# A change to a kernel

A Trainium2 kernel in raw Bass. Each change is traced through the code before it is run; then its result is given, and at the end why.

## The inputs

From the reference program:

~~~python
D_MODEL = 1024
BATCH = 1
SEQ = 1024
DEPTH = 1
DEC_BATCH = 8
DEC_SEQ = 8
PAST_LEN = 1024
PAGE_SIZE = 128
N_HEADS = 8
HEAD_DIM = 64
V_DIM = 2 * HEAD_DIM
QK_WIDTH = N_HEADS * 2 * HEAD_DIM
ATTN_WIDTH = N_HEADS * V_DIM
POOL_WINDOWS = (2, 4, 8, 16)
N_POOL_GROUPS = len(POOL_WINDOWS)
POOL_WIDTH = 1024
POOL_GROUP = POOL_WIDTH // N_POOL_GROUPS
POOL_BUF = max(POOL_WINDOWS) - 1
D_FF = 2816
CONV_W = 3
FFN_BUF = CONV_W - 1
Q_BLOCK = 128
EPS = 1e-6
NEG = -1e30
IN_WIDTH = 2 * QK_WIDTH + ATTN_WIDTH + POOL_WIDTH + 2 * D_MODEL
SPLITS = (QK_WIDTH, 2 * QK_WIDTH, 2 * QK_WIDTH + ATTN_WIDTH,
          2 * QK_WIDTH + ATTN_WIDTH + POOL_WIDTH,
          2 * QK_WIDTH + ATTN_WIDTH + POOL_WIDTH + D_MODEL)
kernel_name = "diffattn_pool_gated_hybrid_step"
~~~

The reference program's inputs, by name, type and shape:

~~~text
x_prompt: float32 [1, 1024, 1024]
x_sample: float32 [8, 8, 1024]
cache_k: float32 [1, 80, 128, 8, 128]
cache_v: float32 [1, 80, 128, 8, 128]
state_pool: float32 [1, 8, 15, 1024]
state_ffn_conv: float32 [1, 8, 2, 5632]
page_table: int32 [8, 8]
norm_mix: float32 [1, 1024]
w_in: float32 [1, 1024, 6144]
q_norm: float32 [1, 2, 64]
k_norm: float32 [1, 2, 64]
lambda_q1: float32 [1, 64]
lambda_k1: float32 [1, 64]
lambda_q2: float32 [1, 64]
lambda_k2: float32 [1, 64]
head_norm: float32 [1, 8, 128]
w_pool: float32 [1, 4, 256, 256]
pool_scale: float32 [1, 4, 256]
w_attn_branch: float32 [1, 1024, 1024]
w_pool_branch: float32 [1, 1024, 1024]
w_out: float32 [1, 1024, 1024]
norm_ffn: float32 [1, 1024]
w_up: float32 [1, 1024, 5632]
conv_w: float32 [1, 3, 5632]
conv_b: float32 [1, 5632]
w_down: float32 [1, 2816, 1024]
~~~

## The kernel

This version passes the check below. Parts that the changes do not touch are left out, as marked.

~~~python
from contextlib import ExitStack
import concourse.bass as bass
from concourse import mybir
F32 = mybir.dt.float32
F32R = mybir.dt.float32r
I32 = mybir.dt.int32
ALU = mybir.AluOpType
ACT = mybir.ActivationFunctionType
AX = mybir.AxisListType
P = 128
EPS = 1e-6
NEG = -1e30
# ... lines 13 to 19 left out
):
    D = x_prompt.shape[2]
    KT = D // P
    SEQ = x_prompt.shape[1]
# ... lines 24 to 26 left out
    QT = SEQ // P
    TT = QT + 1
# ... lines 29 to 37 left out
    FT = FF2 // 2 // P
    SCALE = HD ** -0.5
    assert (D, SEQ, NH, VD, PAGE, NSAMP, QT) == (NH * VD, QT * P, 8, P, P, 64, 8)
# ... lines 41 to 43 left out
    def rows(t):
        return P if t < QT else NSAMP
# ... lines 46 to 62 left out
    class Region:
        def __init__(self, start, end):
            self.at, self.end = start, end
        def __call__(self, name, shape, dt=F32):
# ... lines 67 to 71 left out
            assert self.at <= self.end, (name, self.at - self.end)
# ... lines 73 to 113 left out
    osb = r("osb", [P, QT, VD])
# ... lines 115 to 124 left out
    with ctx:
        PS = ctx.enter_context(nc.psum_tensor("PS", [P, 8, 512], F32))
        scores_ps = PS[:, 0:4, :].rearrange("p (c b) n -> p c (b n)", c=2)
        PJ, B_PT, B_O = 4, 6, 7
# ... lines 129 to 191 left out
        def pe_norm_transposes(e, t):
            e.wait_ge(xn_x, t + 1)
            for half in range(2):
                bank = 2 * (t % 2) + half
                if t >= 2:
                    e.wait_ge(lo_x, 2 * (t - 2) + half + 1)
                for j in range(4):
                    kt = 4 * half + j
                    ins = e.transpose(PS[:, bank, j * P:j * P + rows(t)],
# ... lines 201 to 203 left out
        def pe_project(e, n, slot, s, between, first=False):
            if s == 0 and not first:
                e.wait_ge(w_tail, n * 3 + 3)
            e.wait_ge(pj_free, n * TT + s + 1)
            bank = PJ + (slot + s) % 2
            for kt in range(KT):
                if kt in between:
                    between[kt]()
                if first and kt in (0, 3, 6):
# ... lines 213 to 217 left out
                out = PS[0:rows(s), bank, 0:3 * VD]
# ... lines 219 to 239 left out
        def pe_scores(e, h, slot, s):
            if s == 0:
                e.wait_ge(b7_free, FIRST_USES + h * USES_PER)
            e.wait_ge(exp_done, h * QT + s + 1)
# ... lines 244 to 251 left out
        def pe_probs_transpose(e, h, s, g):
            if g == 0:
                e.wait_ge(p_ready, h * QT + s + 1)
            use = h * PT_AT[QT] + PT_AT[s] + g
# ... lines 256 to 261 left out
        def pe_values(e, h, slot, s, use_o):
            e.wait_ge(b7_free, use_o)
            for kt in range(s + 1):
                g = kt // 4
                use = h * PT_AT[QT] + PT_AT[s] + g
# ... lines 267 to 271 left out
        def pe_head(e, h, slot, proj):
            for s in range(TT):
                if s < QT:
# ... lines 275 to 293 left out
                elif s == QT:
# ... lines 295 to 307 left out
        def pe_phase1(e):
            e.wait_ge(consts, 1)
            pe_norm_transposes(e, 0)
            for s in range(TT):
# ... lines 312 to 314 left out
                pe_project(e, 0, 0, s, {}, first=s == 0)
# ... lines 316 to 323 left out
        def act_split_w(e, m, slot, piece):
            a, b = SPLITS[piece]
            if isinstance(m, int) and m == 0:
# ... lines 327 to 329 left out
            e.activation(w_hi[slot][:, a:b, :, :], w_raw[:, a:b, :, :], ACT.Copy).then_inc(w_head, 1)
        def act_evac_projection(e, n, slot, s, stored):
# ... lines 332 to 334 left out
            e.activation(raw[slot][0:rows(s), s, :], PS[0:rows(s), PJ + (slot + s) % 2, 0:3 * VD],
                         ACT.Copy).then_inc(pj_free, 1)
        def act_evac_qk(e, n, slot, g, use, parts=(0, 1)):
            for part in parts:
# ... lines 339 to 341 left out
                if g < 2:
                    e.activation(dst[slot][:, 3 * g * P:3 * g * P + w], PS[:, B_O, 0:w],
                                 ACT.Copy).then_inc(b7_free, 1)
                else:
                    e.activation(dst_s[:, bass.ds(n, 1), :], PS[:, B_O, 2 * P:w].unsqueeze(1), ACT.Copy)
                    e.activation(dst[slot][:, 3 * g * P:3 * g * P + w], PS[:, B_O, 0:w],
                                 ACT.Copy).then_inc(b7_free, 1)
        def act_evac_probs(e, h, s, g):
            use = h * PT_AT[QT] + PT_AT[s] + g
            e.wait_ge(pt_full, use + 1)
            w = min(4, s + 1 - 4 * g) * P
            e.activation(PTs[(PT_AT[s] + g) % 2][:, 0:w], PS[:, B_PT, 0:w], ACT.Copy).then_inc(pt_free, 1)
        def act_exp(e, h, s):
            e.wait_ge(negm_ready, h * QT + s + 1)
# ... lines 356 to 361 left out
        def act_head(e, h, slot, proj, split, stored):
            for s in range(TT):
# ... lines 364 to 368 left out
                if proj and s == QT:
# ... lines 370 to 373 left out
                if group and proj and s < QT:
# ... lines 375 to 377 left out
                if s < QT:
                    act_exp(e, h, s)
                if group and proj and s < QT:
# ... lines 381 to 383 left out
                if proj and s < QT:
                    act_evac_projection(e, h + 1, 1 - slot, s, stored)
                if s >= 1:
# ... lines 387 to 390 left out
                    e.activation(osb[:, s - 1, :], PS[:, B_O, 0:VD], ACT.Copy).then_inc(b7_free, 1)
# ... lines 392 to 398 left out
        def act_phase1(e):
# ... lines 400 to 405 left out
            for t in range(TT):
                for half in range(2):
                    e.wait_ge(tr_x, 2 * t + half + 1)
                    e.activation(act_hi[:, 4 * half:4 * half + 4, t * P:t * P + rows(t)],
                                 PS[:, 2 * (t % 2) + half, :].rearrange("p (a b) -> p a b", b=P)[:, :, 0:rows(t)],
                                 ACT.Copy).then_inc(hi_x, 1)
# ... lines 412 to 434 left out
        def dve_tail_x(e, t):
            for half in range(2):
                e.wait_ge(hi_x, 2 * t + half + 1)
                src = PS[:, 2 * (t % 2) + half, :].rearrange("p (a b) -> p a b", b=P)[:, :, 0:rows(t)]
                e.tensor_tensor(act_lo[:, 4 * half:4 * half + 4, t * P:t * P + rows(t)], src,
                                act_hi[:, 4 * half:4 * half + 4, t * P:t * P + rows(t)].bitcast(F32),
                                ALU.subtract).then_inc(lo_x, 1)
# ... lines 442 to 452 left out
        def dve_max(e, step, h, s):
            e.wait_ge(s_full, h * QT + s + 1)
# ... lines 455 to 459 left out
        def dve_probs(e, step, h, s):
            e.wait_ge(exp_done, h * QT + s + 2)
# ... lines 462 to 468 left out
        def dve_head(e, step, h, slot, proj):
            for s in range(TT):
                if s >= 1:
                    dve_probs(e, step, h, s - 1)
                if s < QT:
# ... lines 474 to 482 left out
        DVE_HEAD = 4 * QT + 3
        def dve_phase1(e, step):
            e.memset(sst[:, :, :], 1.0).then_inc(sst_set, 1)
            for slot in range(2):
                step(e.memset(raw[slot][NSAMP:P, QT, :], 0.0))
# ... lines 488 to 503 left out
            step(e.tensor_tensor(neglam[:, :], lam_s[:, 3:4], lam_s[:, 2:3], ALU.subtract))
# ... lines 505 to 535 left out
        def pool_split_w(e, m, slot, piece):
            a, b = SPLITS[piece]
            e.wait_ge(w_head, m * 3 + piece + 1)
            e.tensor_tensor(w_lo[slot][:, a:b, :, :], w_raw[:, a:b, :, :],
                            w_hi[slot][:, a:b, :, :].bitcast(F32), ALU.subtract).then_inc(w_tail, 1)
# ... lines 541 to 611 left out
        def sp_store_kv(e, h, slot):
            e.wait_ge(gained_qk, h * 3 + 3)
            for dst_p, dst_s, x in ((k_prompt, k_sample, 1), (v_prompt, v_sample, 2)):
                e.dma_start(dst_p[0, 0][:, bass.ds(h, 1), :].rearrange("(t p) a d -> p t (a d)", p=P),
                            raw[slot][:, 0:QT, x * VD:(x + 1) * VD]).then_inc(kv_st[slot], 16)
                e.dma_start(dst_s[0][:, :, bass.ds(h, 1), :].rearrange("b q a d -> (b q) (a d)"),
                            raw[slot][0:NSAMP, QT, x * VD:(x + 1) * VD]).then_inc(kv_st[slot], 16)
        def sp_load_x(e, t):
            if t >= 3:
                e.wait_ge(tr_x, 2 * (t - 3) + 2)
            src = x_prompt[0, t * P:(t + 1) * P, :] if t < QT else x_sample.rearrange("b q d -> (b q) d")
            e.dma_start(xt[t % 3][0:rows(t), :], src).then_inc(x_ld[t % 3], 16)
        def sp_phase1(e):
# ... lines 625 to 641 left out
            for i, v in enumerate((lambda_q1, lambda_q2, lambda_k1, lambda_k2)):
# ... lines 643 to 691 left out
        PTS_GROUPS = [list(range(NPG)), [NPG]]
# ... lines 693 to 730 left out
        def pe_pages(e, b, par):
            e.wait_ge(pick_done, b + 1)
            def transposed(g):
                e.wait_ge(pts_copied, b * 2 + 1)
                for i, j in enumerate(PTS_GROUPS[g]):
# ... lines 736 to 741 left out
            for g in range(2):
                e.wait_ge(pts_copied, b * 2 + g + 2)
                for i, j in enumerate(PTS_GROUPS[g]):
# ... lines 745 to 756 left out
        def for_sequences(e, first, both, last):
            first(0, 0)
# ... lines 759 to 762 left out
            last(NB - 1, 1)
# ... lines 764 to 772 left out
        def act_keys(e, b, par, store=None):
            for idx in range(KT_PER):
# ... lines 775 to 781 left out
                e.activation(ktp[idx % 4][:, :], PS[:, B_KT + idx % 2, :], ACT.Copy).then_inc(kt_copied, 1)
# ... lines 783 to 787 left out
        def act_pages(e, b, par):
            e.wait_ge(os_st[par], (b - par) * (8 * NH) + 1)
            e.wait_ge(os_full, b + 2)
            e.activation(os_sb[par][:, :], PS[:, B_OS, 0:2 * VD], ACT.Copy).then_inc(os_copied, 1)
# ... lines 792 to 828 left out
        def dve_pages(e, b):
            for g, pages in enumerate(PTS_GROUPS):
# ... lines 831 to 886 left out
        def after_first(j):
            return not (isinstance(j, int) and j == 0)
# ... lines 889 to 903 left out
        N_U, N_GP, N_GA, N_PL, N_PB, N_AB, N_UP = 0, KT, 2 * KT, 3 * KT, 4 * KT, 5 * KT, 6 * KT
# ... lines 905 to 907 left out
        fw_hi, fw_lo, fw_at = [], [], []
        for i in range(2):
            fw_at.append(r.at)
            fw_hi.append(r(f"fw_hi{i}", [P, KT, P], F32R))
            fw_lo.append(r(f"fw_lo{i}", [P, KT, P], F32R))
# ... lines 913 to 977 left out
        def fm_done(e, n):
            e.wait_ge(fm_full, n + 3)
# ... lines 980 to 987 left out
        def fm_load(e, n, src, also_wait=None):
            if not (isinstance(n, int) and n == 0):
# ... lines 990 to 993 left out
        def fm_head(e, n, slot, kts=KT):
            e.wait_ge(fw_ld, n * 16 + 16)
            fm_done(e, n - 2)
            e.activation(fw_hi[slot][:, 0:kts, :], fw_raw[:, 0:kts, :], ACT.Copy).then_inc(fw_head, 1)
        def fm_tail(e, n, slot, kts=KT):
            e.wait_ge(fw_head, n + 1)
            e.tensor_tensor(fw_lo[slot][:, 0:kts, :], fw_raw[:, 0:kts, :],
                            fw_hi[slot][:, 0:kts, :].bitcast(F32), ALU.subtract).then_inc(fw_tail, 1)
        def pe_fm_tile(e, n, slot, hi, lo, k0=0, kts=KT, ready=None):
            e.wait_ge(fw_tail, n + 1)
            e.wait_ge(fm_free, n + 1)
            for kt in range(kts):
                if ready is not None:
                    e.wait_ge(ready, k0 + kt + 1)
                for w, x, first, last in ((fw_hi, hi, True, False), (fw_hi, lo, False, False), (fw_lo, hi, False, True)):
                    for c, (c0, cw) in enumerate(CHUNKS):
                        ins = e.matmul(PS[:, 3 * slot + c, 0:cw], w[slot][:, kt, :],
                                       x[:, k0 + kt, c0:c0 + cw],
                                       start=first and kt == 0, stop=last and kt == kts - 1)
            ins.then_inc(fm_full, 1)
        def pe_fm_tile_by_chunk(e, n, slot, hi, lo, before_chunk):
            e.wait_ge(fw_tail, n + 1)
            e.wait_ge(fm_free, n + 1)
            for c, (c0, cw) in enumerate(CHUNKS):
                before_chunk(c)
                for kt in range(KT):
                    for w, x, first, last in ((fw_hi, hi, True, False), (fw_hi, lo, False, False), (fw_lo, hi, False, True)):
                        ins = e.matmul(PS[:, 3 * slot + c, 0:cw], w[slot][:, kt, :], x[:, kt, c0:c0 + cw],
                                       start=first and kt == 0, stop=last and kt == KT - 1)
# ... lines 1023 to 1027 left out
        def o_index(idx):
            return QT if idx == 0 else idx - 1
# ... lines 1030 to 1089 left out
        def act_phase3(e):
            phase2_over(e)
            e.wait_ge(prep_full, 1)
            for m in range(KT):
# ... lines 1094 to 1104 left out
                e.activation(samples[:, :, 0:BUF], PS[:, 6, 0:NB * BUF].rearrange("p (b x) -> p b x", b=NB),
                             ACT.Copy).then_inc(pre_copied, 1)
                fm_done(e, n)
                b = 3 * (m % 2)
                e.activation(ext[:, BUF:BUF + 2 * CW].rearrange("p (a b) -> p a b", a=2), PS[:, b:b + 2, 0:CW], ACT.Copy)
                e.activation(ext[:, BUF + 2 * CW:BUF + SEQ], PS[:, b + 2, 0:SEQ - 2 * CW], ACT.Copy).then_inc(u_ready, 1)
                e.activation(samples[:, :, BUF:BUF + NS],
                             PS[:, b + 2, SEQ - 2 * CW:TOK - 2 * CW].rearrange("p (b x) -> p b x", b=NB),
                             ACT.Copy).then_inc(fm_free, 1)
                if m:
                    act_u_rows(e, m - 1)
            def gate(dst):
                def body(n, m, slot):
                    fm_head(e, n + 1, 1 - slot)
                    fm_done(e, n)
# ... lines 1120 to 1132 left out
            fm_done(e, N_PL - 1)
# ... lines 1134 to 1136 left out
            for kt in range(4):
                e.activation(act_hi[:, kt, :], dT[:, kt, :], ACT.Copy).then_inc(d_head, 1)
            for g in range(NG):
                n = N_PL + 2 * g
                fm_head(e, n + 1, 1, 2)
                if g < NG - 2:
                    for kt in (2 * g + 4, 2 * g + 5):
                        e.activation(act_hi[:, kt, :], dT[:, kt, :], ACT.Copy).then_inc(d_head, 1)
                for k in range(2):
                    m = 2 * g + k
                    fm_done(e, n + k)
                    for ps, lo, hi in fm_parts(k):
                        ins = e.activation(cols(dT[:, m, :], lo, hi), ps, ACT.Copy,
# ... lines 1150 to 1153 left out
                for k in range(2):
                    m = 2 * g + k
                    e.wait_ge(fm_free, n + k + 3)
                    e.activation(act_hi[:, m, :], dT[:, m, :], ACT.Copy).then_inc(po_head, 1)
            pairs(e, N_PB, lambda n, m, slot: fm_head(e, n + 1, 1 - slot))
            e.wait_ge(ot_done, 2 * TT)
            fm_done(e, N_AB - 1)
            for kt in range(KT):
                e.activation(act_hi[:, kt, :], oT[:, kt, :], ACT.Copy).then_inc(o_head, 1)
            def merged_head(n, m, slot):
                fm_head(e, n + 1, 1 - slot)
                e.wait_ge(m_sum, m + 1)
                e.activation(flat(m_hi, m), flat(sig_a, m), ACT.Copy).then_inc(m_head, 1)
# ... lines 1167 to 1169 left out
            merged_head(N_UP - 2, KT - 2, 0)
            fm_head(e, N_UP, 0)
            fm_done(e, N_UP - 1)
# ... lines 1173 to 1175 left out
            e.activation(m_hi[:, KT - 1, :], sig_a[:, KT - 1, :], ACT.Copy).then_inc(m_head, 1)
        def act_u_rows(e, m):
            e.wait_ge(ur_full, m + 1)
            e.activation(u_rows[:, m * P:(m + 1) * P], PS[0:NSAMP + BUF, 7, 0:P], ACT.Copy).then_inc(ur_copied, 1)
        def dve_pool_tile(e, step, m):
# ... lines 1181 to 1190 left out
            e.scalar_tensor_tensor(out=dT[:, m, 0:SEQ], in0=s[:, BUF:BUF + SEQ], scalar=1.0 / win,
                                   in1=ext[:, BUF:BUF + SEQ], op0=ALU.mult, op1=ALU.subtract)
            v = s[:, BUF + SEQ:UE].rearrange("p (b x) -> p b x", b=NB)
            x = ext[:, BUF + SEQ:UE].rearrange("p (b x) -> p b x", b=NB)
            step(e.scalar_tensor_tensor(out=dT[:, m, SEQ:TOK].rearrange("p (b x) -> p b x", b=NB),
                                        in0=v[:, :, BUF:BUF + NS], scalar=1.0 / win, in1=x[:, :, BUF:BUF + NS],
                                        op0=ALU.mult, op1=ALU.subtract))
            w = win - 1
            step(e.tensor_tensor(dT[:, m, 0:w], s[:, BUF:BUF + w], inv_cnt[:, 0:w], ALU.mult))
            e.tensor_tensor(dT[:, m, 0:w], dT[:, m, 0:w], ext[:, BUF:BUF + w], ALU.subtract).then_inc(d_done, 1)
        def dve_normalize_o(e, step, idx, n_rows=P):
# ... lines 1202 to 1215 left out
        def dve_phase3(e, step):
# ... lines 1217 to 1228 left out
            for g in range(NG):
# ... lines 1230 to 1232 left out
                for k in range(2):
                    m = 2 * g + k
                    e.wait_ge(po_head, m + 1)
                    e.tensor_tensor(act_lo[:, m, :], dT[:, m, :], act_hi[:, m, :].bitcast(F32),
                                    ALU.subtract).then_inc(po_tail, 1)
# ... lines 1238 to 1240 left out
            with e.Fori(0, KT // 2) as i:
                step.n = n0 + i * 2
                for slot in range(2):
                    m = i * 2 + slot
                    dve_normalize_o(e, step, m + 1)
                    fm_done(e, N_PB + m)
# ... lines 1247 to 1252 left out
            for kt in range(KT):
                e.wait_ge(o_head, kt + 1)
                e.tensor_tensor(act_lo[:, kt, :], oT[:, kt, :], act_hi[:, kt, :].bitcast(F32),
                                ALU.subtract).then_inc(o_tail, 1)
            def merge(m, slot, between=lambda kt: None):
                fm_done(e, N_AB + m)
# ... lines 1259 to 1262 left out
                between(0)
                e.wait_ge(fm_free, N_AB + m + 3)
                e.tensor_tensor(flat(sig_a, m), flat(sig_a, m), flat(sig_p, m), ALU.add).then_inc(m_sum, 1)
                between(1)
                e.wait_ge(m_head, m + 1)
                e.tensor_tensor(flat(m_lo, m), flat(sig_a, m), flat(m_hi, m).bitcast(F32),
                                ALU.subtract).then_inc(m_tail, 1)
# ... lines 1270 to 1274 left out
        def dve_d_tail(e, kt):
            e.wait_ge(d_head, kt + 1)
            e.tensor_tensor(act_lo[:, kt, :], dT[:, kt, :], act_hi[:, kt, :].bitcast(F32),
                            ALU.subtract).then_inc(d_tail, 1)
# ... lines 1279 to 1335 left out
        def sp_phase3(e):
# ... lines 1337 to 1365 left out
            fm_load(e, N_UP, matrix_cols(w_up)(0))
# ... lines 1367 to 1388 left out
        def pe_phase4(e):
            for t in range(TT):
                if t < 2:
                    e.wait_ge(fm_free, N_UP + 1 + t)
                if t >= 2:
                    e.wait_ge(x1_done, t - 1)
                for kt in range(KT):
# ... lines 1396 to 1400 left out
                    for a, w, first, last in ((m_h, wo_hi, True, False), (m_h, wo_lo, False, False), (m_l, wo_hi, False, True)):
                        for half in range(2):
                            ins = e.matmul(PS[0:rows(t), 2 * (t % 2) + half, :], a, w[:, kt, half * 512:(half + 1) * 512],
                                           start=first and kt == 0, stop=last and kt == KT - 1)
# ... lines 1405 to 1421 left out
        def act_wo_head(e, kt):
# ... lines 1423 to 1425 left out
            e.activation(wo_hi[:, kt, :], wo_raw[:, kt, :], ACT.Copy).then_inc(wo_head, 1)
        def dve_wo_tail(e, kt):
            e.wait_ge(wo_head, kt + 1)
            e.tensor_tensor(wo_lo[:, kt, :], wo_raw[:, kt, :], wo_hi[:, kt, :].bitcast(F32),
                            ALU.subtract).then_inc(wo_tail, 1)
        def act_phase4(e):
            for kt in range(2, KT):
                act_wo_head(e, kt)
            for t in range(TT + 1):
# ... lines 1435 to 1440 left out
                if t:
                    for half in range(2):
                        e.wait_ge(tr_h, 2 * (t - 1) + half + 1)
                        ps, hi, _ = h_half(t - 1, half)
                        e.activation(hi, ps, ACT.Copy).then_inc(hi_h, 1)
        def dve_phase4(e, step):
            for kt in range(2, KT):
                dve_wo_tail(e, kt)
            e.wait_ge(x1_ld, 16 * TT)
            e.wait_ge(gain_h_ld, 16)
            for t in range(TT):
                e.wait_ge(wo_full, t + 1)
                if t == QT:
                    e.memset(x1[NSAMP:P, t, :], 0.0)
                v = x1[0:rows(t), t, :].rearrange("p (a b) -> p a b", a=2)
                e.tensor_tensor(v, v, PS[0:rows(t), 2 * (t % 2):2 * (t % 2) + 2, :], ALU.add).then_inc(x1_done, 1)
                if t:
                    dve_h_tail(e, t - 1)
                e.wait_ge(rstd_h, t + 1)
                e.scalar_tensor_tensor(out=xn[0:rows(t), :], in0=x1[0:rows(t), t, :], scalar=rst[0:rows(t), t % 4, 0:1],
                                       in1=gain_h[0:rows(t), :], op0=ALU.mult, op1=ALU.mult).then_inc(xn_h, 1)
            dve_h_tail(e, TT - 1)
        def dve_h_tail(e, t):
            for half in range(2):
                e.wait_ge(hi_h, 2 * t + half + 1)
                ps, hi, lo = h_half(t, half)
                e.tensor_tensor(lo, ps, hi.bitcast(F32), ALU.subtract).then_inc(lo_h, 1)
        def pool_phase4(e, step):
            for t in range(TT):
                e.wait_ge(sumsq_h, t + 1)
                pool_rstd(e, step, rst[:, t % 4, 0:1], sst[:, t % 4, 0:1], 1, D).then_inc(rstd_h, 1)
        def sp_phase4(e):
            for t in range(TT):
                e.wait_ge(wo_tail, min(t, KT - 1) + 1)
                src = x_prompt[0, t * P:(t + 1) * P, :] if t < QT else x_sample.rearrange("b q d -> (b q) d")
                e.dma_start(x1[0:rows(t), t, :], src).then_inc(x1_ld, 16)
                if t == 0:
                    e.dma_start(gain_h[:, :], norm_ffn[0:1, :].to_broadcast([P, D])).then_inc(gain_h_ld, 16)
        UNITS = FT // 2
        FE = 2 + SEQ + NB * (2 + NS)
        FC = FE - 2
        r = Region(R1, X0)
        f_hi = [r(f"f_hi{i}", [P, TOK + NSAMP], F32R) for i in range(4)]
        f_lo = [r(f"f_lo{i}", [P, SEQ], F32R) for i in range(4)]
        f_ext = [r(f"f_ext{i}", [P, FE]) for i in range(2)]
        f_c = [r(f"f_c{i}", [P, FE]) for i in range(2)]
        wd_hi = [r(f"wd_hi{i}", [P, D], F32R) for i in range(2)]
        wd_lo = [r(f"wd_lo{i}", [P, D], F32R) for i in range(2)]
        r = Region(R3 + fit(TT, D), STREAM)
        wd_raw = r("wd_raw", [P, D])
        y_part = wd_raw
        st_rows = r("st_rows", [2 + 2 * NB, 4 * P])
        DOWN_USES = 2 * TT + 2
        f_zeros = sem("f_zeros")
        ext_ready = sem("ext_ready")
        conv_done = sem("conv_done")
        st_copied = sem("st_copied")
        silu_done = sem("silu_done")
        prod_ready = sem("prod_ready")
        f_head = sem("f_head")
        f_tail = sem("f_tail")
        wd_ld = sem("wd_ld")
        wd_head = sem("wd_head")
        wd_tail = sem("wd_tail")
        dn_full = sem("dn_full")
        dn_free = sem("dn_free")
        st_st = sem("st_st")
        y_st = sem("y_st")
        y_upper = sem("y_upper")
        y_added = sem("y_added")
        def each_unit(e, body, last):
            body(0, 0, False)
            with e.Fori(0, (UNITS - 3) // 2) as i:
                body(i * 2 + 1, 1, False)
                body(i * 2 + 2, 0, False)
            body(UNITS - 2, 1, False)
            body(UNITS - 1, 0, True)
            last(UNITS, 1)
        def samples(tile, rows_):
            return tile[:, 2 + SEQ:FE].rearrange("p (b x) -> p b x", b=NB)[:, :, rows_]
        def down_tile(u):
            i, half = divmod(u, 2)
            return (i - 1) % TT, half
        def down_uses(j):
# ... lines 1525 to 1530 stand in the diff
            for u, (what, t, half) in enumerate(down_uses(j)):
                use = j * DOWN_USES + u
                e.wait_ge(dn_free, use + 1)
                bank = 6 + u % 2
                if what == "states":
                    for k in range(2):
                        ins = e.transpose(PS[0:2 + 2 * NB, bank, k * P:(k + 1) * P], st_col[par][:, 2 * t + k, :], ident[:, :])
                else:
                    if not waited:
                        e.wait_ge(f_tail, 2 * j + 2)
                        e.wait_ge(wd_tail, 2 * j + 2)
# ... lines 1542 to 1552 stand in the diff
            def before_chunk(c):
                if c == 0:
                    e.wait_ge(lo_h, 2 * 6)
                    e.wait_ge(x1_done, TT)
                elif c == 1:
                    pe_h_transposes(e, TT - 1)
                else:
                    e.wait_ge(lo_h, 2 * TT)
            def unit(j, par, end):
                for q in range(4):
                    if q == 0 and not after_first(j):
# ... lines 1564 to 1570 stand in the diff
            e.wait_ge(prod_ready, 2 * j + k + 1)
            i = 2 * par + k
            e.activation(f_hi[i][:, 0:SEQ], f_c[1][:, 0:SEQ], ACT.Copy)
            e.activation(f_hi[i][:, SEQ:TOK].rearrange("p (b x) -> p b x", b=NB), samples(f_c[1], slice(0, NS)),
                         ACT.Copy).then_inc(f_head, 1)
        def act_phase5(e):
            e.wait_ge(f_zeros, 1)
            def unit(j, par, end):
                for q in range(4):
                    x = 4 * j + q
                    n = N_UP + x
                    if q < 3 or not end:
                        fm_head(e, n + 1, (q + 1) % 2)
                    if q == 0 and after_first(j):
                        act_f_head(e, j - 1, 1 - par, 1)
                    if q == 2:
                        act_f_head(e, j, par, 0)
# ... lines 1588 to 1594 stand in the diff
                        e.activation(wd_hi[k][:, :], wd_raw[:, :], ACT.Copy).then_inc(wd_head, 1)
                    if after_first(j) or q >= 2:
                        e.wait_ge(conv_done, x - 1)
                    fm_done(e, n)
                    ext, b = f_ext[q % 2], 3 * (q % 2)
                    e.activation(ext[:, 2:2 + 2 * CW].rearrange("p (a b) -> p a b", a=2), PS[:, b:b + 2, 0:CW], ACT.Copy)
                    e.activation(ext[:, 2 + 2 * CW:2 + SEQ], PS[:, b + 2, 0:SEQ - 2 * CW], ACT.Copy)
                    e.activation(samples(ext, slice(2, 2 + NS)),
                                 PS[:, b + 2, SEQ - 2 * CW:TOK - 2 * CW].rearrange("p (b x) -> p b x", b=NB),
                                 ACT.Copy).then_inc(fm_free, 1)
                    a = (q % 2) * FT + 2 * j + q // 2
# ... lines 1606 to 1616 stand in the diff
            e.tensor_copy(dst[:, 0:2], f_ext[q % 2][:, SEQ:SEQ + 2])
            e.tensor_copy(dst[:, 2:2 + 2 * NB].rearrange("p (b r) -> p b r", b=NB),
                          samples(f_ext[q % 2], slice(NS, NS + 2))).then_inc(st_copied, 1)
            a = (q % 2) * FT + 2 * j + q // 2
# ... lines 1621 to 1641 stand in the diff
                    if t == 0 and after_first(j):
                        e.wait_ge(st_st, 32 * j + 1)
                    ins = e.tensor_copy(st_rows[:, t * 2 * P:(t + 1) * 2 * P], PS[0:2 + 2 * NB, bank, 0:2 * P])
                else:
                    v = x1[:, t, half * 512:(half + 1) * 512]
                    ins = e.tensor_tensor(v, v, PS[:, bank, :], ALU.add)
                ins.then_inc(dn_free, 1)
                if u == 5 and isinstance(j, int) and j == UNITS - 1:
                    e.wait_ge(y_upper, 1)
                    e.tensor_tensor(x1[0:NSAMP, QT, :], x1[0:NSAMP, QT, :], y_part[0:NSAMP, :], ALU.add).then_inc(y_added, 1)
        def dve_phase5(e, step):
            e.sem_inc(dn_free, 2)
# ... lines 1654 to 1665 stand in the diff
            step(e.memset(f_ext[0][:, 0:2], 0.0))
            e.memset(f_ext[1][:, 0:2], 0.0).then_inc(f_zeros, 1)
            def unit(j, par, end):
                for q in range(4):
                    x = 4 * j + q
                    if q < 3 or not end:
# ... lines 1672 to 1679 stand in the diff
            e.wait_ge(dn_free, j * DOWN_USES + (4 if isinstance(j, int) and j == UNITS - 1 else 2 + DOWN_USES))
        def sp_store_states(e, j):
            src = st_rows[:, :].rearrange("p (v x) -> p v x", v=2)
            e.dma_start(ffn_prompt[0, 0].rearrange("r (v x) -> r v x", v=2)[:, :, bass.ds(j * 2 * P, 2 * P)],
                        src[0:2, :, :]).then_inc(st_st, 16)
            e.dma_start(ffn_sample[0].rearrange("b r (v x) -> (b r) v x", v=2)[:, :, bass.ds(j * 2 * P, 2 * P)],
                        src[2:2 + 2 * NB, :, :]).then_inc(st_st, 16)
        def sp_load_down(e, kt):
            if after_first(kt):
                e.wait_ge(wd_tail, kt)
            e.dma_start(wd_raw[:, :], w_down[0, bass.ds(kt * P, P), :]).then_inc(wd_ld, 16)
        def sp_phase5(e):
            def unit(j, par, end):
                for q in range(4):
                    k = q + 1
                    c = 2 * j * P + (k // 2) * P + (FT * P if k % 2 else 0)
                    if q < 3 or not end:
                        fm_load(e, N_UP + 4 * j + k, w_up_cols(c),
                                (lambda: sp_wait_states(e, j - 1)) if q == 2 and after_first(j) else None)
                    if q == 1 and not after_first(j):
                        e.wait_ge(tr_h, 2 * TT)
                    if q == 2 and after_first(j):
                        sp_store_states(e, j - 1)
                    if q >= 1 and q < 3:
                        sp_load_down(e, 2 * j + q - 1)
            each_unit(e, unit, lambda j, par: (sp_wait_states(e, j - 1), sp_store_states(e, j - 1)))
            for t in range(TT):
                if t < QT:
                    e.wait_ge(dn_free, (UNITS - 1) * DOWN_USES + 2 + 6 + 2 * t)
                else:
                    e.wait_ge(y_added, 1)
                dst = y_prompt[0, t * P:(t + 1) * P, :] if t < QT else y_sample.rearrange("b q d -> (b q) d")
                e.dma_start(dst, x1[0:rows(t), t, :]).then_inc(y_st, 16)
            e.wait_ge(y_st, 16 * TT)
            e.wait_ge(st_st, 32 * UNITS + 1)
        block = ctx.enter_context(nc.Block())
        @block.sync
        def _(e):
            sp_phase1(e)
            sp_phase2(e)
            sp_phase3(e)
            sp_phase4(e)
            sp_phase5(e)
        @block.gpsimd
        def _(e):
            step = Step(e, pool_step)
            pool_constants(e, step)
            pool_phase1(e, step)
            pool_phase2(e, step)
            pool_phase3(e, step)
            pool_phase4(e, step)
            pool_phase5(e, step)
        @block.scalar
        def _(e):
            act_phase1(e)
            act_phase2(e)
            act_phase3(e)
            act_phase4(e)
            act_phase5(e)
        @block.vector
        def _(e):
            step = Step(e, dve_step)
            dve_phase1(e, step)
            dve_phase2(e, step)
            dve_phase3(e, step)
            dve_phase4(e, step)
            dve_phase5(e, step)
        @block.tensor
        def _(e):
            pe_phase1(e)
            pe_phase2(e)
            pe_phase3(e)
            pe_phase4(e)
            pe_phase5(e)
_INS = ['x_prompt', 'x_sample', 'cache_k', 'cache_v', 'state_pool', 'state_ffn_conv', 'page_table',
        'norm_mix', 'w_in', 'q_norm', 'k_norm', 'lambda_q1', 'lambda_k1', 'lambda_q2', 'lambda_k2',
        'head_norm', 'w_pool', 'pool_scale', 'w_attn_branch', 'w_pool_branch', 'w_out', 'norm_ffn',
        'w_up', 'conv_w', 'conv_b', 'w_down']
def kernel(**inputs):
    import numpy as _np
    import concourse.bacc as _bacc
    from concourse import mybir as _mybir
    from concourse.bass_utils import run_bass_kernel_spmd as _run
    shape = {n: inputs[n].shape for n in _INS}
    _, seq, d = shape['x_prompt']
    nb, ns, _ = shape['x_sample']
    heads, vd = shape['cache_k'][3:]
    buf, pool_w = shape['state_pool'][2:]
    conv_rows, ff2 = shape['state_ffn_conv'][2:]
    outs = [(1, seq, d), (nb, ns, d), (1, 1, seq, heads, vd), (1, 1, seq, heads, vd),
            (1, 1, buf, pool_w), (1, 1, conv_rows, ff2), (1, nb, ns, heads, vd), (1, nb, ns, heads, vd),
            (1, nb, buf, pool_w), (1, nb, conv_rows, ff2)]
    nc = _bacc.Bacc("TRN2", target_bir_lowering=False, num_devices=1)
    arrays, args = {}, []
    for name in _INS:
        a = _np.ascontiguousarray(inputs[name])
        arrays[f"in_{name}_dram"] = a
        args.append(nc.dram_tensor(f"in_{name}_dram", a.shape, _mybir.dt.from_np(a.dtype), kind="ExternalInput").ap())
    for i, s in enumerate(outs):
        args.append(nc.dram_tensor(f"out_{i}_dram", s, _mybir.dt.float32, kind="ExternalOutput").ap())
    build_step(nc, *args)
    r = _run(nc, [arrays], core_ids=[0])
    return tuple(r.results[0][f"out_{i}_dram"] for i in range(len(outs)))
~~~

## The check

Each version is built for the chip and then run in the instruction-level simulator with its race detector on. The run must end, and the outputs must be finite and agree with the reference within bounds. A version can fail by a data race, a semaphore race, a deadlock, NaN or inf, wrong values, a read of memory that it has not written, or a refusal by the build. The simulator fills memory that was never written with NaN and refuses most reads of bytes that still belong to an earlier tile.

## Change 1, to the kernel above

~~~diff
--- before.py
+++ after.py
@@ -1525,6 +1525,10 @@
             tiles = [("tile", *down_tile(u)) for u in range(2 * TT)]
             states = [("states", v, None) for v in range(2)]
             return states + tiles if isinstance(j, int) and j == UNITS - 1 else tiles + states
+        wd_last = [(fw_hi[k][:, :, :].rearrange("p a b -> p (a b)"), fw_lo[k][:, :, :].rearrange("p a b -> p (a b)"))
+                   for k in range(2)]
+        def down_weights(j, k):
+            return wd_last[k] if isinstance(j, int) and j == UNITS - 1 else (wd_hi[k][:, :], wd_lo[k][:, :])
         def pe_down(e, j, par):
             e.wait_ge(st_copied, 4 * j + 4)
             waited = False
@@ -1542,11 +1546,12 @@
                         waited = True
                     for k in range(2):
                         f_h = f_hi[2 * par + k][:, t * P:(t + 1) * P]
-                        terms = ((f_h, wd_hi, True, False), (f_h, wd_lo, False, t == QT))
+                        w_h, w_l = down_weights(j, k)
+                        terms = ((f_h, w_h, True, False), (f_h, w_l, False, t == QT))
                         if t < QT:
-                            terms += ((f_lo[2 * par + k][:, t * P:(t + 1) * P], wd_hi, False, True),)
+                            terms += ((f_lo[2 * par + k][:, t * P:(t + 1) * P], w_h, False, True),)
                         for a, w, first, last in terms:
-                            ins = e.matmul(PS[:, bank, :], a, w[k][:, half * 512:(half + 1) * 512],
+                            ins = e.matmul(PS[:, bank, :], a, w[:, half * 512:(half + 1) * 512],
                                            start=first and k == 0, stop=last and k == 1)
                 ins.then_inc(dn_full, 1)
         def pe_phase5(e):
@@ -1564,7 +1569,7 @@
                         pe_fm_tile_by_chunk(e, N_UP, 0, m_hi, m_lo, before_chunk)
                     else:
                         pe_fm_tile(e, N_UP + 4 * j + q, q % 2, m_hi, m_lo)
-                    if q == 0 and after_first(j):
+                    if q == (3 if end else 0) and after_first(j):
                         pe_down(e, j - 1, 1 - par)
             each_unit(e, unit, lambda j, par: pe_down(e, j - 1, 1 - par))
         def act_f_head(e, j, par, k):
@@ -1588,7 +1593,7 @@
                     if q % 2:
                         e.wait_ge(conv_done, x)
                         e.activation(f_c[0][:, 0:FC], f_c[0][:, 0:FC], ACT.Silu).then_inc(silu_done, 1)
-                    if q >= 2:
+                    if q >= 2 and not end:
                         k = q - 2
                         e.wait_ge(wd_ld, (2 * j + k) * 16 + 16)
                         e.wait_ge(dn_full, j * DOWN_USES)
@@ -1606,11 +1611,20 @@
                     pre = ffn_pre[:, :, :, :].rearrange("p a b c -> p (a b) c")[:, bass.ds(a, 1), :]
                     e.activation(samples(ext, slice(0, 2)), pre.rearrange("p a (b r) -> p (a b) r", b=NB),
                                  ACT.Copy).then_inc(ext_ready, 1)
-            each_unit(e, unit, lambda j, par: act_f_head(e, j - 1, 1 - par, 1))
+                    if end and q == 3:
+                        act_wd_last(e, j, 0)
+            def act_wd_last(e, j, k):
+                e.wait_ge(wd_ld, (2 * j + k) * 16 + 16)
+                fm_done(e, N_UP + 4 * j + 2 + k)
+                e.activation(wd_last[k][0], wd_raw[:, :], ACT.Copy).then_inc(wd_head, 1)
+            def last(j, par):
+                act_f_head(e, j - 1, 1 - par, 1)
+                act_wd_last(e, j - 1, 1)
+            each_unit(e, unit, last)
             e.wait_ge(wd_tail, 2 * UNITS)
             e.wait_ge(dn_free, (UNITS - 1) * DOWN_USES + 2 + 4)
             e.activation(y_part[0:NSAMP, :], x1[NSAMP:P, QT, :], ACT.Copy).then_inc(y_upper, 1)
-        def dve_conv(e, step, j, par, q):
+        def dve_conv(e, step, j, par, q, between=lambda: None):
             x = 4 * j + q
             e.wait_ge(ext_ready, x + 1)
             dst = st_col[par][:, 2 * (q % 2) + q // 2, :]
@@ -1621,21 +1635,24 @@
             tap = [conv_c[:, i, bass.ds(a, 1)] for i in range(4)]
             ext, c = f_ext[q % 2], f_c[q % 2][:, 0:FC]
             step(e.tensor_scalar(c, ext[:, 2:FE], tap[2], tap[3], ALU.mult, ALU.add))
+            between()
             step(e.scalar_tensor_tensor(out=c, in0=ext[:, 1:FE - 1], scalar=tap[1], in1=c, op0=ALU.mult, op1=ALU.add))
+            between()
             e.scalar_tensor_tensor(out=c, in0=ext[:, 0:FC], scalar=tap[0], in1=c, op0=ALU.mult, op1=ALU.add
                                    ).then_inc(conv_done, 1)
-        def dve_product(e, j, par, k):
+        def dve_product(e, j, par, k, between=lambda: None):
             e.wait_ge(silu_done, 2 * j + k + 1)
             e.wait_ge(conv_done, 4 * j + 2 * k + 2)
             e.tensor_tensor(f_c[1][:, 0:FC], f_c[1][:, 0:FC], f_c[0][:, 0:FC], ALU.mult).then_inc(prod_ready, 1)
+            between()
             e.wait_ge(f_head, 2 * j + k + 1)
             i = 2 * par + k
             e.tensor_tensor(f_lo[i][:, 0:SEQ], f_c[1][:, 0:SEQ], f_hi[i][:, 0:SEQ].bitcast(F32), ALU.subtract)
             e.tensor_tensor(f_hi[i][:, TOK:TOK + NSAMP].rearrange("p (b x) -> p b x", b=NB), samples(f_c[1], slice(0, NS)),
                             f_hi[i][:, SEQ:TOK].bitcast(F32).rearrange("p (b x) -> p b x", b=NB),
                             ALU.subtract).then_inc(f_tail, 1)
-        def dve_down(e, j):
-            for u, (what, t, half) in enumerate(down_uses(j)):
+        def dve_down(e, j, first=0, end=None):
+            for u, (what, t, half) in list(enumerate(down_uses(j)))[first:end]:
                 e.wait_ge(dn_full, j * DOWN_USES + u + 1)
                 bank = 6 + u % 2
                 if what == "states":
@@ -1654,12 +1671,21 @@
             n0 = step.n
             def unit(j, par, end):
                 step.n = n0 + j * 8
-                if after_first(j):
+                if after_first(j) and not end:
                     dve_down(e, j - 1)
-                for q in range(4):
+                for q in range(3 if end else 4):
                     dve_conv(e, step, j, par, q)
                     if q % 2:
                         dve_product(e, j, par, q // 2)
+                if end:
+                    done = [0]
+                    def two_sums():
+                        dve_down(e, j - 1, done[0], done[0] + 2)
+                        done[0] += 2
+                    dve_conv(e, step, j, par, 3, two_sums)
+                    two_sums()
+                    dve_product(e, j, par, 1, two_sums)
+                    dve_down(e, j - 1, done[0])
             each_unit(e, unit, lambda j, par: dve_down(e, j - 1))
         def pool_phase5(e, step):
             e.wait_ge(wo_full, TT)
@@ -1672,8 +1698,8 @@
                         fm_tail(e, N_UP + x + 1, (q + 1) % 2)
                     if q >= 2:
                         e.wait_ge(wd_head, 2 * j + q - 1)
-                        e.tensor_tensor(wd_lo[q - 2][:, :], wd_raw[:, :], wd_hi[q - 2][:, :].bitcast(F32),
-                                        ALU.subtract).then_inc(wd_tail, 1)
+                        w_h, w_l = wd_last[q - 2] if end else (wd_hi[q - 2][:, :], wd_lo[q - 2][:, :])
+                        e.tensor_tensor(w_l, wd_raw[:, :], w_h.bitcast(F32), ALU.subtract).then_inc(wd_tail, 1)
             each_unit(e, unit, lambda j, par: None)
         w_up_cols = matrix_cols(w_up)
         def sp_wait_states(e, j):
~~~

### Trace

1. The hunks in order.
   - `down_uses`/`wd_last`: new views of `fw_hi[k]`, `fw_lo[k]` as [P, 1024], and a selector `down_weights`.
   - `pe_down`: operands come from `down_weights(j, k)`; PSUM banks 6 and 7 as before.
   - `pe_phase5`: in the end unit, `pe_down(e, j - 1, ...)` moves from after q = 0 to after q = 3.
   - `act_phase5`: the `wd_hi` copy and its `dn_full` wait are skipped in the end unit. `act_wd_last` is added after q = 3 and in `last`.
   - `dve_conv`, `dve_product`, `dve_down`: optional `between`, plus a slice of uses.
   - `dve_phase5`: in the end unit, `dve_down(9)` is split through q = 3 instead of standing first.
   - `pool_phase5`: the end unit's tails go to `wd_last`.
   - `sp_phase5`, `sp_wait_states` and `fm_load` are not altered.

2. Numbers. FF2 is 2 * 2816 = 5632, FT = 22, UNITS = 11. TT = 9, so `DOWN_USES = 2 * TT + 2` = 20. `each_unit` runs body(0, 0), a loop of (11 - 3)//2 = 4 trips giving j = 1..8, then body(9, 1), body(10, 0, True) and last(11, 1). KT = 8, so N_UP = 48. The end unit's tiles are n = 88..91 in slots 0, 1, 0, 1.

3. Are the new views legal and large enough? `fw_hi[k]` is [P, 8, 128] F32R, which is 1024 per partition, equal to D. Slices of 512 fill one 2 KiB bank, which is the Trainium skill's limit for one matmul output (PSUM page). No bytes are added. The ACT output stays F32R, and Pool reads it through `.bitcast(F32)` in SBUF. This closes.

4. Are the last weights overwritten while a tile still reads them? Tile q = 2 (n = 90) is the last reader of slot 0, and q = 3 (n = 91) of slot 1. `act_wd_last(e, 10, 0)` waits `fm_done(e, N_UP + 4 * j + 2 + k)` = fm_done(90), and k = 1 waits fm_done(91). Pool's `fm_tail` reads of `fw_hi` came before those tiles, since PE waits `fw_tail`. Pool writes `fw_lo` only after `e.wait_ge(wd_head, 2 * j + q - 1)`, that is 21 and 22, which follow the ACT copies. The order is sound in both slots.

5. Do unit 9's weights survive until the later `pe_down(9)`? It reads `wd_hi` and `wd_lo`, since j = 9 is not UNITS - 1. In unit 10 ACT skips those writes and Pool writes `wd_last`. Nothing overwrites them. `f_hi[2]`, `f_hi[3]` and `st_col[1]` belong to par 1, while unit 10 writes par 0, whose earlier reader `pe_down(8)` was drained by DVE's `dve_down(8)` at the head of unit 9.

6. Do the split sums cover every use once? `two_sums` runs twice inside `dve_conv`, once after it, and once inside `dve_product`. That is uses 0..7; `dve_down(e, j - 1, done[0])` then takes 8..19. All twenty are covered. PE's wait `dn_free >= use + 1` is fed by these in order.

7. Who else waits on the sums of unit 9? `sp_wait_states(e, j)` waits `dn_free, j * DOWN_USES + (4 if ... j == UNITS - 1 else 2 + DOWN_USES)`. For j = 9 this is 180 + 22 = 202. `e.sem_inc(dn_free, 2)` starts the count at 2; units 0..8 add 180, giving 182. So 202 is reached only when all twenty uses of unit 9 are drained by DVE.

8. Where does SP make that wait? In unit 10 at q = 2, k = 3: `fm_load(e, N_UP + 4 * j + k, w_up_cols(c), (lambda: sp_wait_states(e, j - 1)) if q == 2 and after_first(j) else None)`. This is the load of n = 91, the tile for q = 3. The guard `q < 3 or not end` is true at q = 2, and `after_first(10)` is true, so the wait is emitted.

9. Does the wait stand in front of the load? The lines of `fm_load` that call `also_wait` (among 990 to 993) are left out, so their order is not seen. The name and the passing into the load point to a wait before the `dma_start`; a wait meant to follow it could stand alone, just before `sp_store_states`.

10. With that placement, follow the queues in unit 10.
    - SP: has issued the loads for tiles 88..90 and `sp_load_down(20)`. It then stands at `dn_free >= 202`, with 91 not issued.
    - ACT: at q = 2 it calls `fm_head(e, 91, 1)`, which waits `fw_ld >= 91 * 16 + 16`. That load is not issued, so ACT stops.
    - Pool: `fm_tail(91)` waits `fw_head >= 92` and stops.
    - PE: finishes tiles 88..90 as far as their loads allow, then enters q = 3, where `pe_fm_tile` waits `fw_tail >= 92`. Only after it comes `if q == (3 if end else 0)` with `pe_down(9)`.
    - DVE: conv of q = 2 needs `ext_ready` from ACT, which stopped in `fm_head` before evacuating q = 2. `dve_down(9)` is later still.
    
    So `dn_free` stays at 182. The ring is SP on `dn_free`, `dn_free` on PE's `pe_down(9)`, PE on `fw_tail`, Pool on `fw_head`, ACT on `fw_ld`, and `fw_ld` on SP.

11. Was the ring open before the change? Then `pe_down(9)` followed tile q = 0 (n = 88) and DVE began unit 10 with `dve_down(9)`. Neither needed tile 91, so 202 came before SP's load. Units 1..9 still do this: `q == 0` when `end` is false, and `dve_down` first when `not end`. Only the end unit closes the ring.

12. Remaining places. SP's `sp_load_down(21)` waits `wd_tail >= 21`, fed by Pool after `act_wd_last(10, 0)`; nothing in that chain waits on load 21. ACT's `last` does `act_f_head(10, ..., 1)` before `act_wd_last(10, 1)`, and `prod_ready` for it comes from `dve_product` before its `between()`, so no second ring is visible. `y_part` reuses `wd_raw` after `e.wait_ge(wd_tail, 2 * UNITS)`, which holds.

13. Weighing. Buffers, counts and operands of the new path close. The decisive finding is the unmoved SP wait on unit 9's sums in front of tile 91's load, while those sums now come after tile 91. If the hidden lines place the wait before the DMA, every schedule stops in the last unit, with no earlier fault seen. If they placed it after, nothing found here would fail. The forecast is a deadlock.

Verdict before the run: it deadlocks (chance of passing: 8 in 100).

### Result

The version deadlocked.

~~~text
DeadlockException: Deadlock detected!
simulate(): machine quiescent with 18 timeline(s) still parked — deadlock:
  core 0 I-14282: parked on SemWait { wait: SyncWait { sync_type: semaphore, id: 176, ant_name: Some("fw_tail"), wait_mode: sem_ge_imm, wait_value: Some(92), wait_reg: None }, receive_overhead_ns: 12 }
  core 0 I-1886: parked on SemWait { wait: SyncWait { sync_type: semaphore, id: 234, ant_name: Some("dn_free"), wait_mode: sem_ge_imm, wait_value: Some(202), wait_reg: None }, receive_overhead_ns: 0 }
  core 0 I-2632: parked on SemWait { wait: SyncWait { sync_type: semaphore, id: 175, ant_name: Some("fw_head"), wait_mode: sem_ge_imm, wait_value: Some(92), wait_reg: None }, receive_overhead_ns: 35 }
  core 0 I-4697: parked on SemWait { wait: SyncWait { sync_type: semaphore, id: 174, ant_name: Some("fw_ld"), wait_mode: sem_ge_imm, wait_value: Some(1472), wait_reg: None }, receive_overhead_ns: 4 }
  core 0 I-6847: parked on SemWait { wait: SyncWait { sync_type: semaphore, id: 228, ant_name: Some("f_head"), wait_mode: sem_ge_imm, wait_value: Some(21), wait_reg: None }, receive_overhead_ns: 7 }
[cut]
~~~

## Trying a fix

Step 10 of the trace already found this ring. The printed entries match it: PE on `fw_tail` 92, SP on `dn_free` 202 (step 7), Pool on `fw_head` 92 and ACT on `fw_ld` 1472, which is 91 * 16 + 16. The entry `f_head` 21 fits DVE; the rest is cut.

~~~diff
--- before.py
+++ after.py
@@ -1722,11 +1722,14 @@
                     if q < 3 or not end:
                         fm_load(e, N_UP + 4 * j + k, w_up_cols(c),
-                                (lambda: sp_wait_states(e, j - 1)) if q == 2 and after_first(j) else None)
+                                (lambda: sp_wait_states(e, j - 1)) if q == 2 and after_first(j) and not end else None)
                     if q == 1 and not after_first(j):
                         e.wait_ge(tr_h, 2 * TT)
-                    if q == 2 and after_first(j):
+                    if q == 2 and after_first(j) and not end:
                         sp_store_states(e, j - 1)
                     if q >= 1 and q < 3:
                         sp_load_down(e, 2 * j + q - 1)
+                    if q == 3 and end:
+                        sp_wait_states(e, j - 1)
+                        sp_store_states(e, j - 1)
             each_unit(e, unit, lambda j, par: (sp_wait_states(e, j - 1), sp_store_states(e, j - 1)))
             for t in range(TT):
~~~

SP now issues load 91 and `sp_load_down(e, 21)` before it waits for `dn_free` 202. That second load needs `wd_tail` 21, which rests on tiles 90 and 91 and not on unit 9's states. The store of unit 9 still follows its sums and precedes the wait for 204, and DVE's `st_st` 321 guards `st_rows`. The risk is a race in the reused `fw_hi` and `fw_lo` that the deadlock hid; the printed waits appear to order them. Chance of passing: 84 in 100.

The patched version passed the check.

The run confirms that the ring is gone and that no race or second fault showed behind it; the patched version was not run on a chip. The patch cures the fault and keeps the whole change. It gives up the early place of unit 9's states store, now issued after `sp_load_down(e, 21)`. Wait and store could also stand together in `last`, before unit 10's pair. No run tested the parts of the patch alone.

## Why change 1 failed

The rule comes from the code: an in-order queue must not wait for work that needs something standing later on that same queue, here a DMA. Before the change, unit 9's sums came after the tile of q = 0 and needed nothing that SP had still to load. A chip would hang too: the Trainium skill's page on debugging hangs lists unsatisfiable semaphore waits as a cause of hangs (not run).

The trace in hindsight. The forecast was right, and steps 7 to 10 decided it.

Step 9 rested on the left-out lines of `fm_load`; the message, with SP's wait parked and the load of tile 91 not landed, settles that the wait comes before the DMA. Step 12 saw no second ring, and the patched version's pass fits that.

To carry over. When work is moved later on its queue, check each wait for its completion on every other in-order queue, and whether that wait stands in front of a DMA or another instruction that the moved work now needs, directly or through other queues.
